# A change to a kernel

A Trainium2 kernel in raw Bass. Each change is traced through the code before it is run; then its result is given, and at the end why.

## The inputs

From the reference program:

~~~python
D_MODEL = 1024
BATCH = 1
SEQ = 512
DEPTH = 4
CHUNK = 64
N_META = 16
N_MIXERS = 3
N_POOL_LAYERS = (DEPTH + 2) // 3
N_DIFF_LAYERS = (DEPTH + 1) // 3
N_CONV_LAYERS = DEPTH // 3
POOL_WINDOWS = (2, 4, 8, 16)
POOL_GROUP = D_MODEL // len(POOL_WINDOWS)
DA_HEADS = 8
DA_HEAD_DIM = D_MODEL // (2 * DA_HEADS)
Q_BLOCK = 128
REL_BUCKETS = 32
REL_MAX_DIST = 128
CONV_WIDTH = 31
FFN_HIDDEN = ((8 * D_MODEL + 3 * 256 - 1) // (3 * 256)) * 256
RMS_EPS = 1e-6
LN_EPS = 1e-5
SUBLN_EPS = 1e-5
kernel_name = 'hybrid_pool_diffattn_conformer_trunk'
_drawn_inputs = setup_inputs
def setup_inputs(seed: int = 0) -> dict:
    key = jax.random.key(seed)
    ks = jax.random.split(key, 32)
    D, F = D_MODEL, FFN_HIDDEN
    return {
        'x': _normal(ks[0], (BATCH, SEQ, D), 1.0),
        'meta_tokens': _normal(ks[1], (N_META, D), 1.0),
        'norm_mix_g': 1.0 + _normal(ks[2], (DEPTH, D), 0.05),
        'norm_ffn_g': 1.0 + _normal(ks[3], (DEPTH, D), 0.05),
        'final_norm_g': 1.0 + _normal(ks[4], (D,), 0.05),
        'rel_bias_table': _normal(ks[5], (REL_BUCKETS, DA_HEADS), 0.5),
        'pool_w': _normal(ks[6], (N_POOL_LAYERS, len(POOL_WINDOWS), POOL_GROUP, POOL_GROUP), POOL_GROUP ** -0.5),
        'pool_b': _normal(ks[7], (N_POOL_LAYERS, D), 0.02),
        'pool_scale': 0.5 + _normal(ks[8], (N_POOL_LAYERS, D), 0.05),
        'attn_w_qkv': _normal(ks[9], (N_DIFF_LAYERS, D, 3 * D), D ** -0.5),
        'attn_w_o': _normal(ks[10], (N_DIFF_LAYERS, D, D), D ** -0.5),
        'attn_lambda_q1': _normal(ks[11], (N_DIFF_LAYERS, DA_HEAD_DIM), 0.1),
        'attn_lambda_k1': _normal(ks[12], (N_DIFF_LAYERS, DA_HEAD_DIM), 0.1),
        'attn_lambda_q2': _normal(ks[13], (N_DIFF_LAYERS, DA_HEAD_DIM), 0.1),
        'attn_lambda_k2': _normal(ks[14], (N_DIFF_LAYERS, DA_HEAD_DIM), 0.1),
        'attn_subln_g': 1.0 + _normal(ks[15], (N_DIFF_LAYERS, 2 * DA_HEAD_DIM), 0.05),
        'conv_w_in': _normal(ks[16], (N_CONV_LAYERS, D, 2 * D), D ** -0.5),
        'conv_b_in': _normal(ks[17], (N_CONV_LAYERS, 2 * D), 0.02),
        'conv_dw_w': _normal(ks[18], (N_CONV_LAYERS, CONV_WIDTH, D), CONV_WIDTH ** -0.5),
        'conv_dw_b': _normal(ks[19], (N_CONV_LAYERS, D), 0.02),
        'conv_ln_g': 1.0 + _normal(ks[20], (N_CONV_LAYERS, D), 0.05),
        'conv_ln_b': _normal(ks[21], (N_CONV_LAYERS, D), 0.02),
        'conv_w_out': _normal(ks[22], (N_CONV_LAYERS, D, D), D ** -0.5),
        'conv_b_out': _normal(ks[23], (N_CONV_LAYERS, D), 0.02),
        'ffn_w_gate': _normal(ks[24], (DEPTH, D, F), D ** -0.5),
        'ffn_w_up': _normal(ks[25], (DEPTH, D, F), D ** -0.5),
        'ffn_w_down': _normal(ks[26], (DEPTH, F, D), F ** -0.5),
    }
def setup_inputs(seed=0):
    import zlib
    import numpy as np
    out = dict(_drawn_inputs(seed))
    spreads = {}
    factors = {'conv_b_in': 6.062, 'conv_dw_b': 3.624, 'conv_ln_b': 6.416, 'conv_b_out': 4.35}
    for name, (base, spread) in spreads.items():
        noise = np.random.default_rng([zlib.crc32(name.encode()), seed]).standard_normal(out[name].shape)
        drawn = base * np.exp(spread * noise) if base else spread * noise
        out[name] = __import__('jax').numpy.asarray(drawn.astype(out[name].dtype))
    for name, factor in factors.items():
        out[name] = (out[name] * factor).astype(out[name].dtype)
    return out
~~~

## The kernel

This version passes the check below. Parts that the changes do not touch are left out, as marked.

~~~python
import math
from contextlib import ExitStack
import numpy as np
import concourse.bass as bass
from concourse import mybir
F32 = mybir.dt.float32
F32R = mybir.dt.float32r
I32 = mybir.dt.int32
ALU = mybir.AluOpType
ACT = mybir.ActivationFunctionType
ds = bass.ds
P = 128
D = 1024
SEQ = 512
META = 16
TOK = META + SEQ
HALF = TOK // 2
NB = D // P
PAIRS = NB // 2
NF = 2816 // P
HEADS = 8
HEAD_DIM = 64
BUCKETS = 32
MAX_DIST = 128
CHUNK = 64
TAPS = 31
# ... lines 27 to 37 stand in the diff
SLOT = 1024
SLOTS = 4
HEAD_F = 4
# ... lines 41 to 45 left out
SUB = SLOT // 2
# ... lines 47 to 54 left out
BIAS0 = META + 3 * P
(ROW_MIX, ROW_FFN, ROW_POOL_B, ROW_POOL_S, ROW_CONV_IN, ROW_DW, ROW_DWB, ROW_LNG, ROW_LNB,
# ... lines 57 to 63 stand in the diff
SPREADS = (R_FFN0, R_ATTN, R_FFN1, R_CONV, R_LN, R_FFN2, R_FFN3)
def t5_bucket(rel):
    half, exact = BUCKETS // 2, BUCKETS // 4
# ... lines 67 to 80 left out
def plan():
    cols, first = [], {}
    def phase(name, sizes):
        first[name] = len(cols)
        cols.extend(sizes)
        assert len(cols) % SLOTS == 0
    for layer in range(4):
        if layer in (0, 3):
# ... lines 89 to 101 left out
class Placer:
    def __init__(self, nc, offset, end):
        self.nc, self.offset, self.end = nc, offset, end
    def __call__(self, name, shape, dt=F32):
        tensor = self.nc.alloc_sbuf_tensor_at(name, shape, dt, offset=self.offset)
        self.offset += -(-4 * int(np.prod(shape[1:])) // 32) * 32
        assert self.offset <= self.end, (name, self.offset - self.end)
        return tensor
class Memory:
    def __init__(self, nc, ctx):
        words = nc.sbuf_bytes_remaining // 4 - 16
        base = -(-nc.sbuf_base // 32) * 32
        end = nc.sbuf_base + 4 * words
        ctx.enter_context(nc.sbuf_tensor("arena", [P, words], F32))
        new = Placer(nc, base, end)
# ... lines 117 to 123 left out
        self.ident = new("ident", [P, P])
        self.ones = new("ones", [P, P])
        self.vec = new("vec", [P, NB * ROWS])
        self.rstd = new("rstd", [P, TOK])
        self.sumsq = new("sumsq", [P, TOK])
        self.square = new("square", [P, TOK])
        self.tok_x = new("tok_x", [P, 8])
        self.tok_r = new("tok_r", [P, 8])
        self.tok_t = new("tok_t", [P, 8])
        self.tok_i = new("tok_i", [P, 8], I32)
# ... lines 134 to 157 stand in the diff
        self.t_hi = new("t_hi", [P, PRODUCTS, 4, HALF], F32R)
        self.t_lo = new("t_lo", [P, PRODUCTS, 4, HALF], F32R)
        mix_at = new.offset
        self.gate = new("gate", [P, TOK])
        self.silu = new("silu", [P, TOK])
        self.up = new("up", [P, TOK])
        self.hid = new("hid", [P, TOK])
        new = Placer(nc, keep + 4 * 4 * TOK, keep + 4 * 8 * TOK)
        self.x_low = new("x_low", [P, 4 * TOK])
        new = Placer(nc, keep + 4 * 12 * TOK, keep + 4 * 16 * TOK)
        self.x_high = new("x_high", [P, 4 * TOK])
        new = Placer(nc, mix_at, end)
        self.gate4 = new("gate4", [P, 4, HALF])
        self.up4 = new("up4", [P, 4, HALF])
        new = Placer(nc, keep, end)
# ... lines 173 to 205 left out
        new = Placer(nc, keep, end)
# ... lines 207 to 215 left out
        self.u_hi = new("u_hi", [P, 2, UPAD + TOK], F32R)
        self.u_lo = new("u_lo", [P, 2, UPAD + TOK], F32R)
# ... lines 218 to 222 left out
        new = Placer(nc, conv_at, new.offset)
        self.tap_hi = new("tap_hi", [P, 2, TENSOR_TAPS, P], F32R)
        self.tap_lo = new("tap_lo", [P, 2, TENSOR_TAPS, P], F32R)
        new = Placer(nc, y_at, end)
        self.out_rows = new("out_rows", [P, QT, D])
        self.gain_rows = new("gain_rows", [P, D])
class Semaphores:
    def __init__(self, sem):
        self.x_in = sem("x_in")
# ... lines 232 to 243 left out
        self.rows_turned = sem("rows_turned")
# ... lines 245 to 248 left out
        self.tile_used = sem("tile_used")
        self.h_ready = sem("h_ready")
        self.sumsq_ready = sem("sumsq_ready")
        self.token_sums = sem("token_sums")
# ... lines 253 to 258 left out
        self.pairs_read = sem("pairs_read")
        self.silu_ready = sem("silu_ready")
# ... lines 261 to 269 stand in the diff
        self.z_ready = sem("z_ready")
        self.h_biased = sem("h_biased")
        self.vec_bias_ready = sem("vec_bias_ready")
        self.pooled = sem("pooled")
# ... lines 274 to 281 left out
        self.turned = sem("turned")
# ... lines 283 to 299 left out
        self.u_lo_ready = sem("u_lo_ready")
        self.taps_ready = sem("taps_ready")
        self.conv_done = sem("conv_done")
# ... lines 303 to 327 left out
        self.mixed = sem("mixed")
def wait(eng, sem, value):
# ... lines 330 to 336 stand in the diff
    return sum(x < r for x in SPREADS)
def turn_number(h, what):
# ... lines 339 to 352 left out
def trunk(nc, a, out):
    cols, first = plan()
    tiles = len(cols)
    ctx = ExitStack()
    with ctx:
        m = Memory(nc, ctx)
        s = Semaphores(lambda name: ctx.enter_context(nc.semaphore(name)))
# ... lines 360 to 365 stand in the diff
        def blk(t, d, t0=0, n=TOK):
            return t[:, ds(d * TOK + t0, n)]
        def halves(ap, half=HALF):
            return ap if half == SEQ else ap.rearrange("p (b n) -> p b n", b=2)
        def banks(b, half):
            return ps[:, b, 0:SEQ] if half == SEQ else ps[:, b:b + 2, 0:half]
# ... lines 372 to 374 left out
        def raw_of(kind, c0, c1):
            at = 2 * SLOT * (kind == "up")
# ... lines 377 to 390 left out
        def matrix_of(layer, q, kind):
            return 2 * pair_of(layer, q) + (kind == "up")
# ... lines 393 to 401 stand in the diff
                              (ROW_LNB, "conv_ln_b"), (ROW_CONV_OUT, "conv_b_out")):
                n = a[name].shape[0]
                sp.dma_start(m.vec_rows[row:row + n, :], a[name]).then_inc(s.vec_in, 16)
            sp.dma_start(m.vec_rows[ROW_CONV_IN:ROW_CONV_IN + 2, :],
                         a["conv_b_in"].rearrange("o (r n) -> (o r) n", r=2)).then_inc(s.vec_in, 16)
            sp.dma_start(m.vec_rows[ROW_DW:ROW_DW + TAPS, :], a["conv_dw_w"][0]).then_inc(s.vec_in, 16)
            sp.dma_start(m.vec_rows[ROW_SUBLN:ROW_SUBLN + 1, 0:P], a["attn_subln_g"]).then_inc(s.vec_in, 16)
# ... lines 409 to 412 left out
            def free(off, i, per):
                if off >= SLOTS:
                    sp.wait_ge(s.lo_ready, off + i * per - SLOTS + 1)
# ... lines 416 to 436 left out
            def load_ffn(layer):
# ... lines 438 to 447 left out
                def load_part(i, j):
                    for c in range(4):
# ... lines 450 to 453 left out
                        rows = wd[0:4 * P, :] if j == 0 else wd[ds(i * (4 * P) + 4 * j * P, 4 * P), :]
# ... lines 455 to 470 left out
            for n, name in enumerate(("attn_lambda_q1", "attn_lambda_k1", "attn_lambda_q2", "attn_lambda_k2")):
                sp.dma_start(m.lam_rows[:, n, :], a[name].to_broadcast([P, HEAD_DIM])).then_inc(s.lam_in, 16)
            with nc.allow_non_contiguous_dma(reason="256 values, once"):
                sp.dma_start(m.table[:, :], a["rel_bias_table"].rearrange("b h -> h b")).then_inc(s.table_in, 16)
# ... lines 475 to 483 left out
            w = a["conv_w_in"][0]
# ... lines 485 to 490 stand in the diff
            sp.dma_start(m.gain_rows[:, :], a["final_norm_g"].rearrange("(o n) -> o n", o=1).to_broadcast([P, D]))\
                .then_inc(s.gain_in, 16)
            for i in range(QT):
                sp.wait_ge(s.out_ready, i + 1)
                sp.dma_start(out[0, i * P:(i + 1) * P, :], m.out_rows[:, i, :]).then_inc(s.out_done, 16)
            sp.wait_ge(s.out_done, 16 * QT)
# ... lines 497 to 527 stand in the diff
                wait(pool, s.rstd_sums, spreads(r))
                if r not in SUMS_OF_SQUARES:
                    pool.wait_ge(s.h_ready, NB * hn + 1)
                pool.memset(m.sumsq[:, :], 0.0)
                pool.drain()
                with pool.Fori(0, NB) as d:
                    if r in SUMS_OF_SQUARES:
                        pool.wait_ge(s.square_ready, d + (squares_before(r) + 1))
                        square = blk(m.cv_square if r == R_FFN2 else m.x_square, d)
                    else:
                        pool.wait_ge(s.h_ready, d + (NB * hn + 1))
                        pool.tensor_tensor(m.square[:, :], blk(m.h, d), blk(m.h, d), ALU.mult)
                        pool.drain()
                        square = m.square[:, :]
                    pool.tensor_tensor(m.sumsq[:, :], m.sumsq[:, :], square, ALU.add).then_inc(s.sumsq_ready, 1)
                    pool.drain()
# ... lines 544 to 580 left out
            with pool.Fori(1, HEADS) as hd:
                pool.wait_ge(s.scores_read, hd * 5)
                pool.tensor_copy(m.bias_cur[:, :], m.bias[:, ds(hd * TOK, TOK)]).then_inc(s.bias_cur_ready, 1)
# ... lines 584 to 589 left out
            with pool.Fori(0, NB - 1) as d:
                pool.wait_ge(s.cv_ready, d + 1)
                pool.tensor_tensor(m.cv_sum[:, :], m.cv_sum[:, :], blk(m.cv, d), ALU.add).then_inc(s.cv_summed, 1)
                pool.drain()
            sum_squares(R_FFN2, H_CONV)
            sum_squares(R_POOL3, H_FFN2)
            sum_squares(R_FFN3, H_POOL3)
            sum_squares(R_FINAL, H_FFN3)
        @block.tensor
        def _(pe):
            def chunk(bank, half, slot, col, x_hi, x_lo, begin, end):
# ... lines 601 to 606 left out
            def operand(t, k, t0, half):
                return lambda hf: t[:, k * TOK + t0 + hf * half:k * TOK + t0 + (hf + 1) * half]
# ... lines 609 to 623 stand in the diff
            def spread_rstd(r):
                pe.wait_ge(s.diag_ready, spreads(r) + 1)
                for hf in range(2):
# ... lines 627 to 629 left out
            def pool_layer(name, which, r, yn, hn):
# ... lines 631 to 637 stand in the diff
                    for g in range(4):
# ... lines 639 to 706 stand in the diff
                        for c in range(2):
                            mm = chunk(2 * c, half, (tile0 + c) % SLOTS, k * P, operand(m.y_hi, k, t0, half),
# ... lines 709 to 714 stand in the diff
                        base = 4 * par
                        if head and len(pars) == 1:
                            pass
                        elif head:
                            pe.wait_ge(s.h_ready, NB * hn + 7 + par)
                        else:
                            pe.wait_ge(s.pairs_read, i * 2 + (e0 + par - 1))
# ... lines 722 to 777 left out
            def conv_out():
                tile0 = first["conv_out"]
                def part(g, k):
                    mm = chunk(2 * (g % 4), HALF, (tile0 + g) % SLOTS, k * P, operand(m.cv_hi, k, 0, HALF),
                               operand(m.cv_lo, k, 0, HALF), k == 0, k == NB - 1)
                    if k == NB - 1:
                        mm.then_inc(s.tile_used, 1)
                for g in range(4):
                    pe.wait_ge(s.lo_ready, tile0 + g + 1)
# ... lines 787 to 791 left out
                for g in range(NB):
                    if g >= 4:
                        pe.wait_ge(s.lo_ready, tile0 + g + 1)
# ... lines 795 to 801 stand in the diff
                parts0 = 4 * (1 + MID_PARTS) * layer
                def bank_of(d):
                    return (0, 1, 4, 5)[d % 4] if half == SEQ else 2 * (d % 4)
                def products(i, q, kind):
                    mat = matrix_of(layer, q, kind)
                    fresh = kind == "gate" and q in (0, 2 * MID_PARTS)
                    hi, lo = ring[kind]
                    read = parts0 + 2 * q
                    def product(sub, t, bank):
                        for k in range(4):
                            at = sub * SUB + k * P
# ... lines 813 to 871 left out
                def down():
                    done = pair_of(layer, FFN_PAIRS)
                    def block_of(d, k0, k1):
# ... lines 875 to 877 left out
                        if k1 == LAST_F:
                            mm.then_inc(s.tile_used, 1)
# ... lines 880 to 888 left out
                    for d in range(2, NB):
                        pe.wait_ge(s.lo_ready, down0 + d + 1)
# ... lines 891 to 897 stand in the diff
                    for q in range(2):
                        products(i, q, "gate")
                        products(i, q, "up")
# ... lines 901 to 905 left out
            def project(h, par, c, k0, k1):
                head = isinstance(h, int) and h == 0
                tile0 = first["attn"]
                if k0 == 0:
                    if head and c == 0:
                        pe.wait_ge(s.h_ready, NB * H_FFN0 + 7)
# ... lines 912 to 1061 left out
            def attention_end():
# ... lines 1063 to 1078 left out
                    attn_out(g, HEADS - 1)
                for g in range(3, NB):
# ... lines 1081 to 1096 stand in the diff
                mm = pe.transpose(ps[:, 7, d * ROWS:(d + 1) * ROWS], m.vec_rows[:, d * P:(d + 1) * P],
                                  m.ident[0:ROWS, 0:ROWS])
# ... lines 1099 to 1105 stand in the diff
                for par in range(2):
                    attention_step(i * 2 + par, par, True, True, True)
# ... lines 1108 to 1111 left out
            def fill(n):
# ... lines 1113 to 1126 left out
            fill(28)
            spread_rstd(R_LN)
            fill(28)
# ... lines 1130 to 1136 stand in the diff
                    pe.wait_ge(s.rstd_ready, R_FINAL + 1)
                for d in range(NB):
# ... lines 1139 to 1144 left out
        def ahead(name, n_groups, per_group, rounds):
            t0 = first[name]
            def tiles_of(last, g):
                shift = (rounds - 1) * (n_groups // rounds) * per_group if last else 0
                base = t0 + 2 + g * per_group
# ... lines 1150 to 1153 left out
        def _(act):
# ... lines 1155 to 1166 left out
            def squares(ready, ready0, src, square):
                for d in range(NB):
                    act.wait_ge(ready, ready0 + d + 1)
                    act.activation(blk(square, d), blk(src, d), ACT.Square).then_inc(s.square_ready, 1)
# ... lines 1171 to 1185 left out
            def pool_layer(name, which, r, y_in, hn, yn, row):
                tile0 = first[name]
                for c in (2, 3):
                    split_hi(tile0 + c, 0, 0, cols[tile0 + c])
                if name == "pool0":
                    act.wait_ge(s.vec_ready, 1)
# ... lines 1192 to 1199 stand in the diff
                for d in range(NB):
# ... lines 1201 to 1215 stand in the diff
                    y_hi(d, hn, yn, row, 0, TOK)
                    act.activation(blk(m.x_square, d), blk(m.h, d), ACT.Square).then_inc(s.square_ready, 1)
                if name == "pool0":
                    act.wait_ge(s.rel_ready, 1)
                    act.dma_start(rel_once, m.rel[:, :]).then_inc(s.rel_once_out, 16)
            def ffn(layer, hn, yn, row, t0=0, n=TOK):
                f0, hw = HEAD_F * layer, n // 2
                part0, down0 = first[f"part{layer}"], first[f"down{layer}"]
                def factor_hi(dst, src):
                    act.activation(dst, src, ACT.Copy).then_inc(s.t_hi_ready, 1)
# ... lines 1226 to 1234 left out
                def operands_hi(i, q, kind, step, j=None):
                    mat = matrix_of(layer, q, kind)
                    hi = ring[kind][0]
# ... lines 1238 to 1343 left out
            def attention_step(h, proj, mid, old):
# ... lines 1345 to 1378 left out
                if proj:
                    wait(act, s.scores_done, h * 5)
                    for c, (hi, x) in enumerate(((m.q_hi, m.q), (m.k_hi, m.k))):
                        act.wait_ge(s.qkv_read, h * 3 + (c + 1))
                        act.activation(hi[:, :], x[:, :], ACT.Copy).then_inc(s.qk_hi_ready, 1)
                if mid:
                    weights_hi(h, "w2", 2, 2)
# ... lines 1386 to 1397 stand in the diff
            ffn(0, H_FFN0, Y_ATTN, ROW_MIX + 1)
# ... lines 1399 to 1407 left out
            def conv_gate(c):
# ... lines 1409 to 1411 left out
                for tap in range(TENSOR_TAPS):
                    for dst, w in ((m.tap_hi, m.vec_hi), (m.tap_lo, m.vec_lo)):
                        e = act.activation(dst[:, par, tap, :], m.ident[:, :], ACT.Copy,
                                           scale=w[:, ds(c * ROWS + (ROW_DW + tap), 1)].bitcast(F32))
# ... lines 1416 to 1443 left out
        def _(dve):
            def split_lo(t, i, per, n):
                if n == 0:
                    return
                slot = t % SLOTS
                dve.wait_ge(s.hi_ready, i * per + (t + 1))
                dve.tensor_tensor(m.w_lo[:, slot, 0:n], m.w_raw[:, slot, 0:n],
                                  m.w_hi[:, slot, 0:n].bitcast(F32), ALU.subtract).then_inc(s.lo_ready, 1)
# ... lines 1452 to 1470 left out
            def add_squares(r, j, square):
                dve.wait_ge(s.square_ready, squares_before(r) + 2 * j + 2)
                a, b = blk(square, 2 * j), blk(square, 2 * j + 1)
# ... lines 1474 to 1480 stand in the diff
                                      axis=mybir.AxisListType.X, op=ALU.add)
                    dve.drain()
                e = dve.tensor_scalar(m.tok_x[:, 0:n], sums, 1.0 / D, eps, ALU.mult, ALU.add)
# ... lines 1484 to 1519 left out
                one(n_rounds - 1, True)
# ... lines 1521 to 1553 stand in the diff
            def out_rounds(name, per_group, n_rounds, half, t0, bank_bias, yn, row, sets=(0, 4), early=0):
                def add(d):
                    t = first[name]
                    dve.wait_ge(s.tile_used, d * per_group + (t + per_group))
                    base = sets[parity[0] % len(sets)]
                    parity[0] += 1
                    hd = halves(blk(m.h, d, t0, SEQ if half == SEQ else 2 * half), half)
# ... lines 1561 to 1565 left out
                    e.then_inc(s.h_ready, 1)
                def low(d):
# ... lines 1568 to 1571 left out
            def ffn(layer, r, yn, row, t0=0, half=HALF):
                f0, e0 = HEAD_F * layer, HEAD_F * layer + (NB if layer >= 2 else 0)
# ... lines 1574 to 1816 left out
            def attention_step(h, par, proj, mid, old):
# ... lines 1818 to 1873 left out
                if proj:
                    split_lo(t0 + 5, h, 4, SLOT)
# ... lines 1876 to 1893 stand in the diff
            dve.tensor_tensor(m.pool_bs[:, :, :], by_block[:, ROW_POOL_B:ROW_POOL_B + 2, :],
                              by_block[:, ROW_POOL_S:ROW_POOL_S + 2, :], ALU.mult).then_inc(s.vec_bias_ready, 1)
# ... lines 1896 to 2017 left out
~~~

## The check

Each version is built for the chip and then run in the instruction-level simulator with its race detector on. The run must end, and the outputs must be finite and agree with the reference within bounds. A version can fail by a data race, a semaphore race, a deadlock, NaN or inf, wrong values, a read of memory that it has not written, or a refusal by the build. The simulator fills memory that was never written with NaN and refuses most reads of bytes that still belong to an earlier tile. The race detector takes semaphore waits and drains, with what follows from them, as order. Queue order serves between TensorE's matmuls and transposes, except in the row-tile case below; on another engine it does not order a compute instruction's write after an earlier compute instruction's read, whatever the distance. It also counts as data races, when nothing orders them, two engines on one PSUM bank and 32-partition quadrant, reads included; two matmuls from different row tiles of one tiling mode into one bank and quadrant; and two Pool instructions in which different Q7 cores both read or both write the same 16 partitions, the cores being counted from each operand's start partition. A wait on an engine's compute instruction covers its earlier compute instructions. Most reads of SBUF or PSUM bytes last written under another tensor's name are refused, padding included.

## Change 1, to the kernel above

~~~diff
--- before.py
+++ after.py
@@ -27,11 +27,18 @@
 TENSOR_TAPS = 13
 UPAD = TAPS - 1
 WINDOWS = (2, 4, 8, 16)
+EDGE = max(WINDOWS)
+CUT = 2 * P
+OVER = CUT - EDGE + 1
 TILES = 5
-STEP = (TOK - P) // (TILES - 1)
-BACK = P - STEP
-EDGE = max(WINDOWS)
-TILE_STARTS = tuple(range(0, TOK - P + 1, STEP))
+TILE_STARTS = (0, P, OVER, OVER + P, OVER + 2 * P)
+TILE_ROWS = (P, P, P, P, TOK - OVER - 2 * P)
+WIDE = TOK - CUT
+BAND0 = TILE_STARTS[-1] - CUT
+BAND_N = P + EDGE
+FIRST0 = BAND0 + WIDE + EDGE
+LOW0 = FIRST0 + CUT
+BANDS = LOW0 + EDGE
 QT = SEQ // P
 RMS_EPS, LN_EPS, SUBLN_EPS = 1e-6, 1e-5, 1e-5
 LAM_INIT = 0.8 - 0.6 * math.exp(-0.3 * 1)
@@ -57,7 +64,8 @@
  ROW_CONV_OUT, ROW_SUBLN) = 0, 4, 8, 10, 12, 14, 45, 46, 47, 48, 49
 ROWS = 50
 (R_POOL0, R_FFN0, R_ATTN, R_FFN1, R_CONV, R_LN, R_FFN2, R_POOL3, R_FFN3, R_FINAL) = range(10)
-SUMS_OF_PAIRS = (R_POOL0, R_LN)
+SUMS_OF_ROWS = (R_POOL0,)
+SUMS_OF_PAIRS = (R_LN,)
 SUMS_OF_SQUARES = (R_FFN0, R_FFN2, R_FFN3)
 (H_IN, H_POOL0, H_FFN0, H_ATTN, H_FFN1, H_CONV, H_FFN2, H_POOL3, H_FFN3) = range(9)
 (Y_POOL0, Y_FFN0, Y_ATTN, Y_FFN1, Y_CONV, Y_FFN2, Y_POOL3, Y_FFN3) = range(8)
@@ -134,24 +142,22 @@
         self.lam_s = new("lam_s", [P, 8])
         self.neg_lam = self.lam_s[:, 4:5]
         self.sub_gain = self.lam_s[:, 5:6]
-        self.band = new("band", [P, 4, STEP], F32R)
-        self.edge_hi = new("edge_hi", [P, 4, BACK], F32R)
-        self.edge_lo = new("edge_lo", [P, 4, EDGE], F32R)
         self.pool_bs = new("pool_bs", [P, 2, NB])
         keep = new.offset
         new = Placer(nc, keep, end)
-        self.x_rows = new("x_rows", [P, QT, D])
-        self.meta_rows = new("meta_rows", [META, D])
-        self.vec_rows = new("vec_rows", [ROWS, D])
+        self.z_hi = new("z_hi", [P, TILES, D], F32R)
+        z_lo_at = new.offset
+        self.z_lo = new("z_lo", [P, TILES, D], F32R)
+        self.bands = new("bands", [P, 4, BANDS], F32R)
+        self.x_square = new("x_square", [P, NB * TOK])
         self.lam_rows = new("lam_rows", [P, 4, HEAD_DIM])
         self.lam_prod = new("lam_prod", [P, HEAD_DIM])
         self.table = new("table", [HEADS, BUCKETS])
         self.rel = new("rel", [HEADS, REL_PITCH])
-        self.x_square = new("x_square", [P, NB * TOK])
-        self.z_hi = new("z_hi", [P, TILES, D], F32R)
-        self.z_lo = new("z_lo", [P, TILES, D], F32R)
-        self.band_raw = new("band_raw", [P, 4, STEP])
-        self.edge_raw = new("edge_raw", [P, 4, BACK])
+        self.vec_rows = new("vec_rows", [ROWS, D])
+        self.x_rows = new("x_rows", [P, TILES, D])
+        new = Placer(nc, z_lo_at, z_lo_at + 4 * TILES * D)
+        self.bands_raw = new("bands_raw", [P, 4, LOW0])
         new = Placer(nc, keep, end)
         self.hid_hi = new("hid_hi", [P, NB * TOK], F32R)
         self.hid_lo = new("hid_lo", [P, NB * TOK], F32R)
@@ -261,9 +267,12 @@
         self.hid_ready = sem("hid_ready")
         self.hid_hi_ready = sem("hid_hi_ready")
         self.hidden_ready = sem("hidden_ready")
+        self.tok_cleared = sem("tok_cleared")
         self.band_built = sem("band_built")
         self.band_hi_ready = sem("band_hi_ready")
         self.band_ready = sem("band_ready")
+        self.bands_out = sem("bands_out")
+        self.bands_in = sem("bands_in")
         self.tok_ready = sem("tok_ready")
         self.z_done = sem("z_done")
         self.z_hi_ready = sem("z_hi_ready")
@@ -330,7 +339,7 @@
     if not (isinstance(value, int) and value <= 0):
         eng.wait_ge(sem, value)
 def pool_sums(r):
-    return sum(x not in SUMS_OF_PAIRS for x in range(r))
+    return sum(x not in SUMS_OF_PAIRS + SUMS_OF_ROWS for x in range(r))
 def squares_before(r):
     return NB * sum(x in SUMS_OF_PAIRS + SUMS_OF_SQUARES for x in range(r))
 def spreads(r):
@@ -360,6 +369,7 @@
         raw_in = [ctx.enter_context(nc.semaphore(f"raw_in{i}")) for i in range(SLOTS)]
         ps = ctx.enter_context(nc.psum_tensor("ps", [P, 8, 512], F32))
         rel_once = nc.dram_tensor("rel_once", [HEADS, REL_PITCH], F32, kind="Internal").ap()
+        bands_dram = nc.dram_tensor("bands_scratch", [P, 4, BANDS], F32R, kind="Internal").ap()
         rel_dram = nc.dram_tensor("rel_scratch", [HEADS, P, REL_PITCH], F32, kind="Internal").ap()
         def vec_col(row, block):
             return m.vec[:, ds(block * ROWS + row, 1)]
@@ -393,9 +403,11 @@
         block = ctx.enter_context(nc.Block())
         @block.sync
         def _(sp):
-            for i in range(QT):
-                sp.dma_start(m.x_rows[:, i, :], a["x"][0, i * P:(i + 1) * P, :]).then_inc(s.x_in, 16)
-            sp.dma_start(m.meta_rows[:, :], a["meta_tokens"]).then_inc(s.x_in, 16)
+            sp.dma_start(m.x_rows[0:META, 0, :], a["meta_tokens"]).then_inc(s.x_in, 16)
+            sp.dma_start(m.x_rows[META:P, 0, :], a["x"][0, 0:P - META, :]).then_inc(s.x_in, 16)
+            for i in range(1, TILES):
+                t, n = TILE_STARTS[i] - META, TILE_ROWS[i]
+                sp.dma_start(m.x_rows[0:n, i, :], a["x"][0, t:t + n, :]).then_inc(s.x_in, 16)
             sp.wait_ge(s.vec_zeroed, 1)
             for row, name in ((ROW_MIX, "norm_mix_g"), (ROW_FFN, "norm_ffn_g"), (ROW_POOL_B, "pool_b"),
                               (ROW_POOL_S, "pool_scale"), (ROW_DWB, "conv_dw_b"), (ROW_LNG, "conv_ln_g"),
@@ -485,6 +497,9 @@
             load_pairs("conv_in", w[:, 0:D], w[:, D:2 * D], NB)
             load_out("conv_out", a["conv_w_out"][0], (8,), 4)
             load_ffn(2)
+            sp.wait_ge(s.bands_out, 16)
+            sp.wait_ge(s.tile_used, first["down2"] + 1)
+            sp.dma_start(m.bands[:, :, :], bands_dram).then_inc(s.bands_in, 16)
             load_pool("pool3", 1)
             load_ffn(3)
             sp.wait_ge(s.tile_used, tiles)
@@ -497,31 +512,37 @@
         @block.gpsimd
         def _(pool):
             pool.memset(m.vec_rows[:, :], 0.0).then_inc(s.vec_zeroed, 1)
+            pool.memset(m.tok_x[:, :], 1.0).then_inc(s.tok_cleared, 1)
             pool.memset(m.ident[:, :], 0.0)
             pool.memset(m.ones[:, :], 1.0)
             pool.drain()
             pool.affine_select(out=m.ident[:, :], in_=m.ident[:, :], compare_op=ALU.not_equal, fill=1.0, base=0,
                                pattern=[[-1, P]], channel_multiplier=1).then_inc(s.consts_ready, 1)
+            pool.memset(m.bands_raw[:, :, :], 0.0)
+            pool.drain()
             for g, win in enumerate(WINDOWS):
-                pool.memset(m.band_raw[:, g, :], 1.0 / win)
-                pool.memset(m.edge_raw[:, g, :], 1.0 / win)
+                for at in (BAND0, FIRST0):
+                    pool.memset(m.bands_raw[:, g, at:at + BAND_N], 1.0 / win)
             pool.drain()
             for g, win in enumerate(WINDOWS):
                 for t in range(win - 1):
-                    pool.memset(m.edge_raw[:, g, t:t + 1], 1.0 / (t + 1))
+                    pool.memset(m.bands_raw[:, g, FIRST0 + t:FIRST0 + t + 1], 1.0 / (t + 1))
             pool.drain()
-            for t, n, back in ((m.band_raw, STEP, BACK), (m.edge_raw, BACK, 0)):
-                pool.affine_select(out=t[:, :, :], in_=t[:, :, :], compare_op=ALU.is_ge, fill=0.0, base=back,
-                                   pattern=[[0, 4], [1, n]], channel_multiplier=-1)
+            for at in (BAND0, FIRST0):
+                t = m.bands_raw[:, :, at:at + BAND_N]
+                pool.affine_select(out=t, in_=t, compare_op=ALU.is_ge, fill=0.0, base=0, pattern=[[0, 4], [1, BAND_N]],
+                                   channel_multiplier=-1)
             pool.drain()
-            for t, n, back in ((m.band_raw, STEP, BACK), (m.edge_raw, BACK, 0)):
+            for at in (BAND0, FIRST0):
                 for g, win in enumerate(WINDOWS):
-                    pool.affine_select(out=t[:, g, :], in_=t[:, g, :], compare_op=ALU.is_ge, fill=0.0,
-                                       base=win - 1 - back, pattern=[[-1, n]], channel_multiplier=1)
+                    t = m.bands_raw[:, g, at:at + BAND_N]
+                    pool.affine_select(out=t, in_=t, compare_op=ALU.is_ge, fill=0.0, base=win - 1, pattern=[[-1, BAND_N]],
+                                       channel_multiplier=1)
             pool.drain()
-            for t, n, back in ((m.band_raw, STEP, BACK), (m.edge_raw, BACK, 0)):
-                diagonal = m.ident[:, back:back + n].rearrange("p (o c) -> p o c", o=1).to_broadcast([P, 4, n])
-                e = pool.tensor_tensor(t[:, :, :], t[:, :, :], diagonal, ALU.subtract)
+            diagonal = m.ident[:, :].rearrange("p (o c) -> p o c", o=1).to_broadcast([P, 4, P])
+            for at in (BAND0, FIRST0):
+                t = m.bands_raw[:, :, at:at + P]
+                e = pool.tensor_tensor(t, t, diagonal, ALU.subtract)
             e.then_inc(s.band_built, 1)
             def sum_squares(r, hn):
                 wait(pool, s.token_sums, r)
@@ -609,15 +630,19 @@
             def sum_tokens(r, starts=(0, 128, 256, 384, TOK - P), bank=7):
                 pe.wait_ge(s.sumsq_ready, NB * (pool_sums(r) + 1))
                 for n, t in enumerate(starts):
-                    mm = pe.matmul(ps[:, bank, n:n + 1], m.sumsq[:, t:t + P], m.ones[:, 0:1], start=True, stop=True)
+                    if t + P > TOK:
+                        pe.matmul(ps[:, bank, n:n + 1], m.sumsq[:, TOK - P:TOK], m.ones[:, 0:1], start=True, stop=True)
+                    rows = min(P, TOK - t)
+                    mm = pe.matmul(ps[0:rows, bank, n:n + 1], m.sumsq[:, t:t + rows], m.ones[:, 0:1], start=True,
+                                   stop=True)
                 mm.then_inc(s.token_sums, 1)
-            def sum_squares(r, square, between=None, starts=(0, 128, 256, 384, TOK - P)):
+            def sum_squares(r, square, between=None):
                 nth = SUMS_OF_PAIRS.index(r)
                 for j in range(PAIRS):
                     if between and j > 0:
                         between()
                     pe.wait_ge(s.square_pairs, PAIRS * nth + j + 1)
-                    for n, t in enumerate(starts):
+                    for n, t in enumerate((0, 128, 256, 384, TOK - P)):
                         mm = pe.matmul(ps[:, 7, n * PAIRS + j:n * PAIRS + j + 1], blk(square, 2 * j, t, P),
                                        m.ones[:, 0:1], start=True, stop=True)
                 mm.then_inc(s.token_sums, 1)
@@ -631,7 +656,8 @@
                 t0 = first[name]
                 def rows_times_weights(i):
                     base = 2 * (i % 4)
-                    if i == 3:
+                    rows = TILE_ROWS[i]
+                    if i == 3 and r not in SUMS_OF_ROWS:
                         pe.wait_ge(s.rstd_ready, r + 1)
                     if i == 4:
                         pe.wait_ge(s.z_ready, TILES * which + 1)
@@ -639,68 +665,56 @@
                         if i == 0:
                             pe.wait_ge(s.lo_ready, t0 + g + 1)
                             pe.wait_ge(s.y_ready, NB * yn + 2 * g + 2)
-                        out = ps[:, base + g // 2, (g % 2) * 256:(g % 2 + 1) * 256]
+                        out = ps[0:rows, base + g // 2, (g % 2) * 256:(g % 2 + 1) * 256]
                         for k in range(2):
                             at = (2 * g + k) * TOK + TILE_STARTS[i]
                             for n, (y, w) in enumerate(((m.y_hi, m.w_hi), (m.y_lo, m.w_hi), (m.y_hi, m.w_lo))):
-                                mm = pe.matmul(out, y[:, at:at + P], w[:, (t0 + g) % SLOTS, k * 256:(k + 1) * 256],
+                                mm = pe.matmul(out, y[:, at:at + rows], w[:, (t0 + g) % SLOTS, k * 256:(k + 1) * 256],
                                                start=k == 0 and n == 0, stop=k == 1 and n == 2)
                         if i == TILES - 1:
                             mm.then_inc(s.tile_used, 1)
                     if i < TILES - 1:
                         mm.then_inc(s.z_done, 1)
-                def windows(d):
-                    g, base = d // 2, (2, 4, 6, 0, 4, 6, 4, 6)[d]
-                    if d >= 4:
-                        pe.wait_ge(s.h_ready, NB * hn + (2, 3, 5, 6)[d - 4])
-                    for i in range(TILES):
-                        if d == 0 and i == 0:
-                            pe.wait_ge(s.z_ready, TILES * which + TILES - 1)
-                        if d == 0 and i == TILES - 1:
-                            pe.wait_ge(s.z_ready, TILES * (which + 1))
-                        hi, lo = (t[:, i, d * P:(d + 1) * P] for t in (m.z_hi, m.z_lo))
-                        if i == 0:
-                            edge = m.edge_hi[:, g, :]
-                            pe.matmul(ps[:, base, 0:BACK], hi, edge, start=True, stop=False)
-                            pe.matmul(ps[:, base, 0:BACK], lo, edge, start=False, stop=False)
-                            pe.matmul(ps[:, base, 0:EDGE], hi, m.edge_lo[:, g, :], start=False, stop=True)
-                        out0 = TILE_STARTS[i] + BACK
-                        cuts = [(out0, min(out0 + STEP, HALF)), (max(out0, HALF), out0 + STEP)]
-                        for c0, c1 in cuts:
-                            if c0 < c1:
-                                at = c0 - HALF * (c0 >= HALF)
-                                out = ps[:, base + (c0 >= HALF), at:at + c1 - c0]
-                                for n, z in enumerate((hi, lo)):
-                                    mm = pe.matmul(out, z, m.band[:, g, c0 - out0:c1 - out0], start=n == 0, stop=n == 1)
-                    mm.then_inc(s.pooled, 1)
                 pe.wait_ge(s.h_ready, NB * hn)
-                if r in SUMS_OF_PAIRS:
-                    sum_squares(r, m.x_square, starts=TILE_STARTS)
+                if r in SUMS_OF_ROWS:
                     for i in range(TILES):
                         rows_times_weights(i)
+                    pe.wait_ge(s.band_ready, 1)
                 else:
                     rows_times_weights(0)
                     rows_times_weights(1)
                     sum_tokens(r, TILE_STARTS)
                     for i in range(2, TILES):
                         rows_times_weights(i)
-                pe.wait_ge(s.band_ready, 1)
-                for d in range(NB):
-                    windows(d)
-            def convolve(c, par):
-                pe.wait_ge(s.taps_ready, c + 1)
-                pe.wait_ge(s.u_lo_ready, c + 1)
-                for tap in range(TENSOR_TAPS):
-                    for n, (w, u) in enumerate(((m.tap_hi, m.u_hi), (m.tap_hi, m.u_lo), (m.tap_lo, m.u_hi))):
-                        for hf in range(2):
-                            mm = pe.matmul(ps[:, 4 * par + 2 + hf, 0:HALF], w[:, par, tap, :],
-                                           u[:, par, tap + hf * HALF:tap + (hf + 1) * HALF],
-                                           start=tap == 0 and n == 0, stop=tap == TENSOR_TAPS - 1 and n == 2)
-                mm.then_inc(s.conv_done, 1)
-            def pair_layer(name, n, e0, r, yn, hn, t0, half, conv=False):
+                    pe.wait_ge(s.bands_in, 16)
+            def windows(d, which, hn):
+                g, base = d // 2, 4 + 2 * (d % 2)
+                low, high = ps[:, base, CUT:512], ps[:, base + 1, 0:WIDE]
+                def z_of(i):
+                    if d == 0:
+                        pe.wait_ge(s.z_ready, TILES * which + i + 1)
+                    return [t[0:TILE_ROWS[i], i, d * P:(d + 1) * P] for t in (m.z_hi, m.z_lo)]
+                if d >= 2:
+                    pe.wait_ge(s.h_ready, NB * hn + d - 1)
+                hi, lo = z_of(0)
+                pe.matmul(low, hi, m.bands[:, g, FIRST0:FIRST0 + CUT], start=True, stop=False)
+                pe.matmul(low, lo, m.bands[:, g, FIRST0:FIRST0 + CUT], start=False, stop=False)
+                pe.matmul(low[:, 0:EDGE], hi, m.bands[:, g, LOW0:BANDS], start=False, stop=False)
+                for i, out, c0, c1 in ((1, low, 0, CUT), (2, high, 0, WIDE), (3, high, 0, WIDE), (4, high, 0, WIDE)):
+                    hi, lo = z_of(i)
+                    at = BAND0 + c0 + (CUT if i > 1 else 0) - TILE_STARTS[i]
+                    for n, z in enumerate((hi, lo)):
+                        mm = pe.matmul(out[:, c0:c1], z, m.bands[0:TILE_ROWS[i], g, at:at + c1 - c0],
+                                       start=i == 2 and n == 0, stop=i in (1, 4) and n == 1)
+                mm.then_inc(s.pooled, 1)
+            def pair_layer(name, n, e0, r, yn, hn, t0, half, conv=False, pooled=None):
                 tile0 = first[name]
                 def head_by_blocks():
-                    pe.wait_ge(s.h_ready, NB * hn + 4)
+                    if pooled is None:
+                        pe.wait_ge(s.h_ready, NB * hn + 4)
+                    else:
+                        for d in range(3):
+                            windows(d, pooled, hn)
                     pe.wait_ge(s.lo_ready, tile0 + 2)
                     for k in range(NB):
                         pe.wait_ge(s.y_ready, NB * yn + k + 1)
@@ -709,6 +723,8 @@
                                        operand(m.y_lo, k, t0, half), k == 0, k == NB - 1)
                             if k == NB - 1:
                                 mm.then_inc(s.tile_used, 1)
+                        if pooled is not None and k + 3 < NB:
+                            windows(k + 3, pooled, hn)
                     sum_tokens(r)
                 def pairs(i, head, pars=range(2)):
                     for par in pars:
@@ -795,7 +811,7 @@
                         pe.wait_ge(s.h_ready, NB * H_CONV + g - 3)
                     for k in range(NB - 2 if g < 4 else 0, NB):
                         part(g, k)
-            def ffn(layer, r, yn, hn, t0=0, half=HALF):
+            def ffn(layer, r, yn, hn, t0=0, half=HALF, pooled=None):
                 e0 = HEAD_F * layer + (NB if layer >= 2 else 0)
                 hw = min(half, SEQ // 2) if half == SEQ else half
                 part0, down0 = first[f"part{layer}"], first[f"down{layer}"]
@@ -891,7 +907,7 @@
                         if d >= 4:
                             pe.wait_ge(s.h_ready, NB * (hn + 1) + d - 3)
                         block_of(d, 0, LAST_F)
-                pair_layer(f"up{layer}", HEAD_F, e0, r, yn, hn, t0, half)
+                pair_layer(f"up{layer}", HEAD_F, e0, r, yn, hn, t0, half, pooled=pooled)
                 part(0, 0)
                 pe.wait_ge(s.t_ready, 4 * (layer + 1))
                 with pe.Fori(0, MID_PARTS) as i:
@@ -1081,16 +1097,14 @@
                     for k in range(HEADS):
                         attn_out(g, k)
             pe.wait_ge(s.consts_ready, 1)
-            pe.wait_ge(s.x_in, 16 * (QT + 1))
+            pe.wait_ge(s.x_in, 16 * (TILES + 1))
             for d in range(NB):
-                mm = pe.transpose(ps[:, 6, d * META:(d + 1) * META], m.meta_rows[:, d * P:(d + 1) * P],
-                                  m.ident[0:META, 0:META])
-            mm.then_inc(s.rows_turned, 1)
-            for d in range(NB):
-                wait(pe, s.h_ready, d - 5)
-                for i in range(QT):
-                    mm = pe.transpose(ps[:, d % 6, i * P:(i + 1) * P], m.x_rows[:, i, d * P:(d + 1) * P],
-                                      m.ident[:, :])
+                wait(pe, s.h_ready, d - 2)
+                for i, t in enumerate(TILE_STARTS):
+                    n = OVER - P if i == 1 else TILE_ROWS[i]
+                    at = 512 - OVER + t if t < OVER else t - OVER
+                    mm = pe.transpose(ps[:, 2 * (d % 3) + (t >= OVER), at:at + n], m.x_rows[0:n, i, d * P:(d + 1) * P],
+                                      m.ident[0:n, 0:n])
                 mm.then_inc(s.rows_turned, 1)
             pe.wait_ge(s.vec_in, 16 * 11)
             for d in range(NB):
@@ -1099,7 +1113,7 @@
             mm.then_inc(s.rows_turned, 1)
             pe.wait_ge(s.vec_ready, 1)
             pool_layer("pool0", 0, R_POOL0, Y_POOL0, H_POOL0)
-            ffn(0, R_FFN0, Y_FFN0, H_POOL0)
+            ffn(0, R_FFN0, Y_FFN0, H_POOL0, pooled=0)
             attention_step(0, 0, True, False, False)
             attention_step(1, 1, True, True, False)
             with pe.Fori(1, HEADS // 2) as i:
@@ -1130,7 +1144,7 @@
             conv_out()
             ffn(2, R_FFN2, Y_FFN2, H_CONV)
             pool_layer("pool3", 1, R_POOL3, Y_POOL3, H_POOL3)
-            ffn(3, R_FFN3, Y_FFN3, H_POOL3, META, SEQ)
+            ffn(3, R_FFN3, Y_FFN3, H_POOL3, META, SEQ, pooled=1)
             pe.wait_ge(s.h_ready, NB * (H_FFN3 + 1))
             for i in range(QT):
                 if i == 3:
@@ -1192,8 +1206,7 @@
                     for d in range(NB):
                         y_hi(d, H_IN, Y_POOL0, ROW_MIX + 0, 0, TOK)
                     act.wait_ge(s.band_built, 1)
-                    act.activation(m.band[:, :, :], m.band_raw[:, :, :], ACT.Copy)
-                    act.activation(m.edge_hi[:, :, :], m.edge_raw[:, :, :], ACT.Copy).then_inc(s.band_hi_ready, 1)
+                    act.activation(m.bands[:, :, 0:LOW0], m.bands_raw[:, :, :], ACT.Copy).then_inc(s.band_hi_ready, 1)
                 else:
                     act.wait_ge(s.token_sums, r + 1)
                 act.wait_ge(s.vec_bias_ready, 1)
@@ -1201,15 +1214,18 @@
                     act.wait_ge(s.y_ready, NB * y_in + d + 1)
                     act.activation(blk(m.h, d), blk(m.h, d), ACT.Identity, bias=m.pool_bs[:, which, d:d + 1])\
                        .then_inc(s.h_biased, 1)
+                if name == "pool0":
+                    act.wait_ge(s.band_ready, 1)
+                    act.dma_start(bands_dram, m.bands[:, :, :]).then_inc(s.bands_out, 16)
                 act.wait_ge(s.tok_ready, which + 1)
                 for i in range(TILES):
                     if i < TILES - 1:
                         act.wait_ge(s.z_done, (TILES - 1) * which + i + 1)
                     else:
                         act.wait_ge(s.tile_used, tile0 + 4)
-                    base = 2 * (i % 4)
-                    act.activation(m.z_hi[:, i, :].rearrange("p (b n) -> p b n", b=2), ps[:, base:base + 2, :], ACT.Copy,
-                                   scale=m.tok_r[:, i:i + 1]).then_inc(s.z_hi_ready, 1)
+                    base, n = 2 * (i % 4), TILE_ROWS[i]
+                    act.activation(m.z_hi[0:n, i, :].rearrange("p (b n) -> p b n", b=2), ps[0:n, base:base + 2, :],
+                                   ACT.Copy, scale=m.tok_r[0:n, i:i + 1]).then_inc(s.z_hi_ready, 1)
                 for c in (4, 5):
                     split_hi(tile0 + c, 0, 0, cols[tile0 + c])
                 for d in range(NB):
@@ -1386,12 +1402,18 @@
                     exponentials(h1, 4)
                 if old and not mid:
                     o_hi(h2)
-            squares(s.h_ready, 0, m.h, m.x_square)
+            act.wait_ge(s.tok_cleared, 1)
+            act.wait_ge(s.x_in, 16 * (TILES + 1))
+            for i, n in enumerate(TILE_ROWS):
+                e = act.activation(m.x_square[0:n, (i % 4) * D:(i % 4 + 1) * D], m.x_rows[0:n, i, :], ACT.Square,
+                                   accum_out=m.tok_x[0:n, i:i + 1])
+            e.then_inc(s.token_sums, 1)
             for t in range(2):
                 split_hi(t, 0, 0, cols[t])
             pool_layer("pool0", 0, R_POOL0, Y_POOL0, H_POOL0, Y_FFN0, ROW_FFN + 0)
             act.wait_ge(s.lam_sums, 1)
             act.activation(m.lam_s[:, 2:4], m.lam_s[:, 0:2], ACT.Exp).then_inc(s.lam_exps, 1)
+            act.wait_ge(s.bands_out, 16)
             act.wait_ge(s.rel_once_out, 16)
             act.dma_start(rel_dram, rel_once.rearrange("h (o n) -> h o n", o=1).to_broadcast([HEADS, P, REL_PITCH]))\
                 .then_inc(s.rel_out, 16)
@@ -1474,7 +1496,7 @@
                 dve.tensor_tensor(a, a, b, ALU.add).then_inc(s.square_pairs, 1)
             def rstd_of(r, eps, n=5, spread=True):
                 dve.wait_ge(s.token_sums, r + 1)
-                sums = ps[:, 7, 0:n]
+                sums = m.tok_x[:, 0:n] if r in SUMS_OF_ROWS else ps[:, 7, 0:n]
                 if r in SUMS_OF_PAIRS:
                     sums = m.tok_x[:, 0:n]
                     dve.tensor_reduce(out=sums, in_=ps[:, 7, 0:n * PAIRS].rearrange("p (n j) -> p n j", j=PAIRS),
@@ -1521,33 +1543,33 @@
             def pool_layer(name, which, r, yn, hn, row):
                 tile0 = first[name]
                 def add_windows(d):
-                    base = (2, 4, 6, 0, 4, 6, 4, 6)[d]
+                    base = 4 + 2 * (d % 2)
                     dve.wait_ge(s.h_biased, NB * which + d + 1)
                     dve.wait_ge(s.pooled, NB * which + d + 1)
-                    hd = halves(blk(m.h, d))
-                    dve.scalar_tensor_tensor(out=hd, in0=banks(base, HALF), scalar=vec_col(ROW_POOL_S + which, d), in1=hd,
-                                             op0=ALU.mult, op1=ALU.add).then_inc(s.h_ready, 1)
+                    means = ps[:, base:base + 2, :].rearrange("p b n -> p (b n)")[:, CUT:CUT + TOK]
+                    dve.scalar_tensor_tensor(out=blk(m.h, d), in0=means, scalar=vec_col(ROW_POOL_S + which, d),
+                                             in1=blk(m.h, d), op0=ALU.mult, op1=ALU.add).then_inc(s.h_ready, 1)
                 for c in (2, 3):
                     split_lo(tile0 + c, 0, 0, cols[tile0 + c])
                 if name == "pool0":
                     for d in range(NB):
                         y_lo(d, Y_POOL0, ROW_MIX + 0, 0, TOK)
                     dve.wait_ge(s.band_hi_ready, 1)
-                    dve.tensor_tensor(m.edge_lo[:, :, :], m.edge_raw[:, :, 0:EDGE], m.edge_hi[:, :, 0:EDGE].bitcast(F32),
-                                      ALU.subtract).then_inc(s.band_ready, 1)
+                    dve.tensor_tensor(m.bands[:, :, LOW0:BANDS], m.bands_raw[:, :, FIRST0:FIRST0 + EDGE],
+                                      m.bands[:, :, FIRST0:FIRST0 + EDGE].bitcast(F32), ALU.subtract)\
+                       .then_inc(s.band_ready, 1)
                 rstd_of(r, RMS_EPS, TILES, False)
                 for i in range(TILES):
-                    base = 2 * (i % 4)
+                    base, n = 2 * (i % 4), TILE_ROWS[i]
                     dve.wait_ge(s.z_hi_ready, TILES * which + i + 1)
-                    two = [t[:, i, :].rearrange("p (b n) -> p b n", b=2) for t in (m.z_lo, m.z_hi)]
-                    dve.scalar_tensor_tensor(out=two[0], in0=ps[:, base:base + 2, :], scalar=m.tok_r[:, i:i + 1],
+                    two = [t[0:n, i, :].rearrange("p (b n) -> p b n", b=2) for t in (m.z_lo, m.z_hi)]
+                    dve.scalar_tensor_tensor(out=two[0], in0=ps[0:n, base:base + 2, :], scalar=m.tok_r[0:n, i:i + 1],
                                              in1=two[1].bitcast(F32), op0=ALU.mult, op1=ALU.subtract)\
                        .then_inc(s.z_ready, 1)
                 for d in range(NB):
+                    if d < 2:
+                        split_lo(tile0 + 4 + d, 0, 0, cols[tile0 + 4 + d])
                     add_windows(d)
-                    if d in (1, 3):
-                        c = 4 + d // 2
-                        split_lo(tile0 + c, 0, 0, cols[tile0 + c])
                     if d > 0:
                         y_lo(d - 1, yn, row, 0, TOK)
                 y_lo(NB - 1, yn, row, 0, TOK)
@@ -1876,18 +1898,13 @@
                 if old and not mid:
                     norm_rows(h2, h)
                     o_lo(h2)
-            dve.wait_ge(s.rows_turned, 1)
-            dve.tensor_copy(m.h[:, :].rearrange("p (d n) -> p d n", d=NB)[:, :, 0:META],
-                            ps[:, 6, 0:NB * META].rearrange("p (d n) -> p d n", d=NB))
             for d in range(NB):
-                dve.wait_ge(s.rows_turned, d + 2)
-                dve.tensor_copy(blk(m.h, d, META, SEQ), ps[:, d % 6, :]).then_inc(s.h_ready, 1)
-                if d >= 3 and d % 2 == 1:
-                    add_squares(R_POOL0, d // 2 - 1, m.x_square)
-            add_squares(R_POOL0, PAIRS - 1, m.x_square)
+                dve.wait_ge(s.rows_turned, d + 1)
+                turned = ps[:, 2 * (d % 3):2 * (d % 3) + 2, :].rearrange("p b n -> p (b n)")[:, 512 - OVER:512 - OVER + TOK]
+                dve.tensor_copy(blk(m.h, d), turned).then_inc(s.h_ready, 1)
             for t in range(2):
                 split_lo(t, 0, 0, cols[t])
-            dve.wait_ge(s.rows_turned, NB + 2)
+            dve.wait_ge(s.rows_turned, NB + 1)
             dve.tensor_copy(m.vec[:, :], ps[:, 7, 0:NB * ROWS]).then_inc(s.vec_ready, 1)
             dve.drain()
             by_block = m.vec[:, :].rearrange("p (d r) -> p r d", d=NB)
~~~

### Trace

1. The diff in order.
- Constants: EDGE=16, CUT=256, OVER=241, TILE_STARTS=(0,128,241,369,497), TILE_ROWS=(128,128,128,128,31), WIDE=272, BAND0=241, BAND_N=144, FIRST0=529, LOW0=785, BANDS=801. SUMS_OF_ROWS is new.
- Memory: `z_hi`, `z_lo`, `x_square` are moved, `bands` is new in place of `band`, `edge_hi` and `edge_lo`, and `x_rows` becomes [P, 5, D]. `bands_raw` lies over `z_lo`.
- Semaphores `tok_cleared`, `bands_out`, `bands_in`, and DRAM `bands_scratch`.
- SP: x_rows loads, and a bands reload before pool3.
- Pool: `tok_x` memset, bands construction.
- PE: `sum_tokens` with a short tile; `rows_times_weights` with 31 rows; `windows` moved into `head_by_blocks` and using banks 4 to 7; input transposes into banks 0 to 5.
- ACT: squares with `accum_out`, bands copy, bands DMA, short z tile.
- DVE: rstd source, `add_windows` banks, low bands, input copy.

2. Band geometry. In `at = BAND0 + c0 + (CUT if i > 1 else 0) - TILE_STARTS[i]`, tile 1 gives 113..369, tile 2 gives 256..528, tile 3 gives 128..400, tile 4 gives 0..272. For tile 2, band column j is 15+c, and the token distance is 256+c-(241+p) = j-p, as it must be. The last read column, 527, is below FIRST0=529. The filled part has 144 columns, and p=127 with window 16 reaches j=142. Tile 0's first two matmuls read 529..785, ending at LOW0. Outputs 256 and up need tokens from 241, where tile 2 starts. The geometry closes.

3. Accumulation flags. `low` starts at tile 0 and stops at tile 1 in bank `base`. `high` starts at `i == 2` and stops at tile 4 in bank `base + 1`. There is one open group per bank, so neither start clears the other's bits. DVE reads flat columns 256..784 of the two banks, which are low 256..511 and high 0..271. Closed.

4. Input transposes. For d=0, tile 0 goes to bank 0 at 271..399, tile 1 with n=113 at 399..512, tile 2 to bank 1 at 0..128, tile 3 at 128..256, tile 4 at 256..287. DVE reads from 271 for 528 columns, so up to 799 = 512+287. `wait(pe, s.h_ready, d - 2)` at d=3 waits for 1, which is the read of banks 0 and 1. `rows_turned` counts 8, then the vector turn makes 9 = NB+1. `x_in` counts 2+4 = 6 loads = TILES+1. Closed.

5. Row sums. Pool fills all of `tok_x` with 1.0; ACT waits `tok_cleared`, then writes five columns and increments `token_sums` once. DVE waits for 1, so rows 31..127 of column 4 are defined. PE's next increment belongs to R_FFN0, behind z, which needs `tok_ready` and hence the first increment, so no increments mix. Tile 4 of the squares writes x_square columns 0..1023 again, rows 0..30, on the same engine as tile 0's write. The stated exclusion for queue order is a write after a read; this is a write after a write, and nothing reads the bytes between. Whether the detector objects is not settled by the printed rules.

6. Does `z_lo` overwrite `bands_raw` while that is read? DVE reads `bands_raw` and increments `band_ready`. Queue order does not cover DVE's own later write of `z_lo`. But ACT executes `act.wait_ge(s.band_ready, 1)` before its z activations, and DVE waits `s.z_hi_ready` from those. ACT's own read is covered by `band_hi_ready`. The chain closes it.

7. Short tile. `sum_tokens` at t=497 first writes all 128 partitions of column 4 from `m.sumsq[:, TOK - P:TOK]`, then overwrites rows 0..30 with start set. All 128 rows that DVE reads are thus written. z operands are read only over `0:TILE_ROWS[i]`. Closed.

8. PSUM banks when windows begin. `rows_times_weights(i)` uses `base = 2 * (i % 4)`: tile 0 in banks 0,1; tile 1 in 2,3; tile 2 in 4,5; tile 3 in 6,7; tile 4 in 0,1. The readers of tile 2 are ACT, `ps[0:n, base:base + 2, :]` into `z_hi`, then DVE, `in0=ps[0:n, base:base + 2, :]` into `z_lo`, whose increment makes `z_ready` 3.
The old d=0 windows used base 2 and waited for `z_ready` 4 (`TILES * which + TILES - 1`) before the first matmul. The new code has `base = 4 + 2 * (d % 2)`, which is 4 for d=0, and this sequence:
`hi, lo = z_of(0)`
`pe.matmul(low, hi, m.bands[:, g, FIRST0:FIRST0 + CUT], start=True, stop=False)`
`z_of(0)` waits for `TILES * which + 0 + 1`, which is 1 for pool0. `low` is `ps[:, 4, 256:512]`. Is anything else holding PE until tile 2 has been read?

9. PE's path in pool0: tile 4's rows wait for `z_ready` 1, because it reuses banks 0,1. Then comes `pe.wait_ge(s.band_ready, 1)`, satisfied before any z activation. `ffn(0, ..., pooled=0)` reaches `pair_layer`, and `head_by_blocks` now replaces its `h_ready` wait with `windows(d, pooled, hn)`. For d=0 the `if d >= 2` wait does not apply. Some lines of `ffn` and of `pair_layer` before the call are left out; the printed ones add no wait on z tiles.
With `z_ready` = 1, DVE has finished tile 0 only. DVE then needs tile 1, and ACT and DVE both still owe their reads of banks 4,5 for tile 2. PE may issue three matmuls into bank 4 at this value, and the tile 1 pair at `z_ready` 2, both before 3. Only `high` in bank 5 comes after `z_of(2)`, which waits for 3.

10. The overlap is in bytes too: tile 2's outputs fill all 512 columns of bank 4 (g=0 and g=1), and `low` overwrites 256..511, the g=1 product. The Trainium skill's PSUM page says a TensorE write against a ScalarE or VectorE read of one bank and quadrant is a collision even on disjoint columns, and that software must guard by bank. No semaphore path runs from those reads to the `low` matmul. In pool3 the thresholds are 6 for the first matmul and 8 needed, with `bands_in` saying nothing about z reads, so the hole repeats.

11. Later windows. windows(1) uses banks 6,7 after d=0 waited for `z_ready` 5, which covers tile 3. windows(2) waits `h_ready` NB*hn+1, DVE's read of banks 4,5 for d=0. Head chunks use banks 0..3, and tile 4's reads there are covered by 5. Only d=0 is open.

12. bands reload. SP waits `tile_used` of the first down2 tile before writing `m.bands`; the sizes of the FFN buffers beneath depend on PRODUCTS, whose value is left out. No cycle shows: down2's first tile needs no pool3 load.

13. Ranking. The unordered bank 4 write of step 9 is met in the first pool layer and rests on printed lines. It involves ACT and DVE reads against a PE write, so the race detector should report it before any value is compared. The x_square rewrite and the hidden FFN overlap are weaker suspicions. The forecast is a data race on PSUM bank 4.

Verdict before the run: it fails with a data race (chance of passing: 7 in 100).

### Result

The version was refused by the build.

~~~text
ValueError: only gpsimd can initiate dmas that cast (dtypes that differ, or float32r to float32r), but attempted to cast in_=AP(tensor=DRamTensorHandle(name='bands_scratch', shape=VecI64([128, 4, 801]), dtype=dt.float32r, base_partition=0, manual_sbuf_range=None, manual_base_name=None, donated_from=None), offset=0, ap=[[3204, 128], [801, 4], [1, 801]], const_val=None, runtime_checks=(), dep_tracking_offset=None) to out=AP(tensor=SBTensorHandle(name='bands_69', shape=VecI64([128, 4, 801]), dtype=dt.float32r, base_partition=0, manual_sbuf_range=(166496, 179312), manual_base_name='bands', donated_from=None), offset=0, ap=[[3204, 128], [801, 4], [1, 801]], const_val=None, runtime_checks=(), dep_tracking_offset=None)
  line 2032, in kernel: trunk(nc, a, out)
  line 404, in trunk: @block.sync
  line 502, in _: sp.dma_start(m.bands[:, :, :], bands_dram).then_inc(s.bands_in, 16)
~~~

## Trying a fix

The message refuses the reload `sp.dma_start(m.bands[:, :, :], bands_dram)`: both `[128, 4, 801]` operands are float32r, and only gpsimd may start a DMA that casts, float32r to float32r included. The change's `F32R` for `bands_scratch` and the SP reload set it off; ACT's store of `m.bands` has the same slip. The store can be a plain F32 copy through `bitcast(F32)`. The reload should still write `bands` as float32r, since matmuls read it so, and therefore belongs on Pool, with SP's two waits. Separately, steps 8 to 10 hold: `windows(0)` writes bank 4 at `z_ready` 1, before tile 2's reads, so its first wait has to ask for 3 in each pool layer. The change also deletes `convolve`, which `pairs` still calls for `conv_in`; it has to come back.

~~~diff
--- before.py
+++ after.py
@@ -370,5 +370,5 @@
         ps = ctx.enter_context(nc.psum_tensor("ps", [P, 8, 512], F32))
         rel_once = nc.dram_tensor("rel_once", [HEADS, REL_PITCH], F32, kind="Internal").ap()
-        bands_dram = nc.dram_tensor("bands_scratch", [P, 4, BANDS], F32R, kind="Internal").ap()
+        bands_dram = nc.dram_tensor("bands_scratch", [P, 4, BANDS], F32, kind="Internal").ap()
         rel_dram = nc.dram_tensor("rel_scratch", [HEADS, P, REL_PITCH], F32, kind="Internal").ap()
         def vec_col(row, block):
@@ -498,7 +498,4 @@
             load_out("conv_out", a["conv_w_out"][0], (8,), 4)
             load_ffn(2)
-            sp.wait_ge(s.bands_out, 16)
-            sp.wait_ge(s.tile_used, first["down2"] + 1)
-            sp.dma_start(m.bands[:, :, :], bands_dram).then_inc(s.bands_in, 16)
             load_pool("pool3", 1)
             load_ffn(3)
@@ -614,4 +611,7 @@
                 pool.drain()
             sum_squares(R_FFN2, H_CONV)
+            pool.wait_ge(s.bands_out, 16)
+            pool.wait_ge(s.tile_used, first["down2"] + 1)
+            pool.dma_start(m.bands[:, :, :], bands_dram).then_inc(s.bands_in, 16)
             sum_squares(R_POOL3, H_FFN2)
             sum_squares(R_FFN3, H_POOL3)
@@ -693,5 +693,5 @@
                 def z_of(i):
                     if d == 0:
-                        pe.wait_ge(s.z_ready, TILES * which + i + 1)
+                        pe.wait_ge(s.z_ready, TILES * which + max(i, 2) + 1)
                     return [t[0:TILE_ROWS[i], i, d * P:(d + 1) * P] for t in (m.z_hi, m.z_lo)]
                 if d >= 2:
@@ -708,4 +708,14 @@
                                        start=i == 2 and n == 0, stop=i in (1, 4) and n == 1)
                 mm.then_inc(s.pooled, 1)
+            def convolve(c, par):
+                pe.wait_ge(s.taps_ready, c + 1)
+                pe.wait_ge(s.u_lo_ready, c + 1)
+                for tap in range(TENSOR_TAPS):
+                    for n, (w, u) in enumerate(((m.tap_hi, m.u_hi), (m.tap_hi, m.u_lo), (m.tap_lo, m.u_hi))):
+                        for hf in range(2):
+                            mm = pe.matmul(ps[:, 4 * par + 2 + hf, 0:HALF], w[:, par, tap, :],
+                                           u[:, par, tap + hf * HALF:tap + (hf + 1) * HALF],
+                                           start=tap == 0 and n == 0, stop=tap == TENSOR_TAPS - 1 and n == 2)
+                mm.then_inc(s.conv_done, 1)
             def pair_layer(name, n, e0, r, yn, hn, t0, half, conv=False, pooled=None):
                 tile0 = first[name]
@@ -1217,5 +1227,5 @@
                 if name == "pool0":
                     act.wait_ge(s.band_ready, 1)
-                    act.dma_start(bands_dram, m.bands[:, :, :]).then_inc(s.bands_out, 16)
+                    act.dma_start(bands_dram, m.bands[:, :, :].bitcast(F32)).then_inc(s.bands_out, 16)
                 act.wait_ge(s.tok_ready, which + 1)
                 for i in range(TILES):
~~~

The store has F32 on both sides and gpsimd starts the casting reload, so the refusal should go; `convolve` returns unchanged. Values already rounded should survive the second rounding. Pool reaches the reload after the R_FFN2 sums and before work that needs all of down2, so no cycle shows. The wait for 3 covers banks 4 and 5. The remaining risk lies in left-out FFN buffers beneath `bands` and in faults that the refusal hid. Chance of passing: 62 in 100.

The patched version failed with a data race.

~~~text
RaceCondition: Single-core race (core 0)
WRITE(x_square_70) without proper synchronization with prior op WRITE(x_square_70) which is Activation instruction #1, but this WRITE is only synchronized with Activation instructions through #0.
Prior Instruction I-12795 : ACT Activation wait:S[x_in]>=96 out=[dt.float32@x_square_70_set:[[4224, 128], [1, 1024]], dt.float32@tok_x_61_set:[[8, 128], [1, 1]]] in=[dt.float32@x_rows_76_set:[[5120, 128], [1, 1024]], 0, 1, 0] func=ActivationFunctionType.Square 
Current Instruction I-12799 : ACT Activation out=[dt.float32@x_square_70_set:[[4224, 31], [1, 1024]], dt.float32@tok_x_61_set+4:[[8, 31], [1, 1]]] in=[dt.float32@x_rows_76_set+4096:[[5120, 31], [1, 1024]], 0, 1, 0] func=ActivationFunctionType.Square  update:S[token_sums]++1
~~~

### A second try, on top of the first

The run shows that the first fault is gone: the build now passes, and a race that it hid shows, the one step 5 left open. In ACT's new loop, `(i % 4) * D` sends tiles 0 and 4 both to `x_square` columns 0 to 1023. The prior instruction, `out` of 128 partitions, is tile 0; the current one, 31 partitions from `x_rows` offset 4096, is tile 4. It comes four activations later with no wait or drain between, and the detector does not take ACT's queue order for write after write. `x_square` has 8 * 528 = 4224 columns, too few for five tiles of 1024, so a fifth slot would overflow. The repair has to order the reuse: a drain on ACT before tile 4. `tok_x` columns are distinct, so they need nothing.

~~~diff
--- before.py
+++ after.py
@@ -1416,4 +1416,6 @@
             act.wait_ge(s.x_in, 16 * (TILES + 1))
             for i, n in enumerate(TILE_ROWS):
+                if i == 4:
+                    act.drain()
                 e = act.activation(m.x_square[0:n, (i % 4) * D:(i % 4 + 1) * D], m.x_rows[0:n, i, :], ACT.Square,
                                    accum_out=m.tok_x[0:n, i:i + 1])
~~~

The drain completes tile 0's write before tile 4 reuses its columns, and it waits on no other engine, so no deadlock can come of it. No count or address moves. The race stopped the run near its start, so almost all of the layers, the Pool reload of `bands`, the 31-row matmuls and the buffers laid over `z_hi` and `bands` are still untested. A further hidden fault is the main risk. Chance of passing: 66 in 100.

The patched version passed the check.

The run confirms the refusal and the `x_square` race gone in the simulator, not on a chip. The bank 4 wait and restored `convolve` were not tested alone; who calls `convolve` was a guess at left-out lines. The first try's wait for 3 "in each pool layer" counts from the layer's own start: in pool3 the same line asks for 8. The patch cures the faults. The drain also waits for tiles 1 to 3, and the wait for 3 gives up `windows(0)` overlapping tile 2's reads, an overlap that bank 4 does not allow anyway. "The repair has to order the reuse" is too strong: other storage for tile 4 would do.

## Why change 1 failed

The rule that decides is the builder's: a DMA into float32r counts as a cast even from float32r, and casts are gpsimd's. The Trainium skill's page "DMA: Bandwidth & Descriptors" gives the same reason, that a float32r source is read as float32. Before the change the band tensors were built on chip, with float32r written by ACT and DVE instructions, and no DMA carried them.

The second fault has another rule: on ACT, queue order does not serve the race detector between two writes of the same bytes either. A wait or a drain has to stand between them, or the bytes have to differ. Before the change `squares` gave each block its own columns of `x_square`. Nothing printed reads the squares of the row tiles, since `accum_out` carries the sums, so the drain cures this fault for the check.

On a chip. The build refuses this version, so no program exists and nothing reaches a chip.

The trace in hindsight. Step 12 is where the trace went wrong. It took up the reload of `m.bands` but asked only about space and a wait cycle, and assumed that the transfer itself was legal. The `F32R` in both declarations, the issuing engine `sp` and the DMA page's cast row would have shown the refusal. The ACT store got no dtype check either.

Step 1 also missed that the diff deletes `def convolve(c, par)`. Its callers are not printed, so a name error was only likely from the page; the first try restores the function.

Step 5 found the rewrite of `x_square` and left it open; the first try's run shows that the detector objects. The bank 4 hole of steps 8 to 10 follows from the printed waits, with some lines of `ffn` and `pair_layer` left out, but no run reached it: the patched version waits for `z_ready` 3 in pool0 and 8 in pool3 before the first d=0 matmul. Step 13 ranked a race first although a build refusal comes before any simulated race, and of the races it called the one that later showed a weaker suspicion.

To carry over. When a change adds a DMA that touches a float32r tensor, check both dtypes against the issuing engine: a float32r destination counts as a cast even from a float32r source, so it must be issued from gpsimd, while a store can avoid the cast with a float32 bitcast into float32 DRAM.
